# Two-layer hybrid encoder: rotary grouped attention, then gated linear attention

A Trainium2 kernel in Tile, and a series of changes to it. Each change is traced through the code, then its result is given.

The kernel keeps activations as a high and a low F32R part in `uh` and `ul`, and the main projections sum three matmuls (high-high, high-low, low-high) per contraction block into a PSUM tile. Layer 0 runs attention over 512 tokens plus 16 meta tokens and stores the gated heads in `og_d`; layer 1 runs gated linear attention and adds residuals. The layer-0 output projection is a Winograd scheme with seven half-size products per pair of output blocks: `sums_of` builds the input combinations `T1` to `T4`, `Pair` builds the weight sums, and `pair_products` recombines the results into `y_d`. A small `Clock` decides where side work is traced between matmuls. Tile derives all semaphores from the traced accesses, and the tile pools limit how many buffers of a tag are live.

## The inputs

The reference program's inputs, by name, type and shape:

~~~text
x: float32 [1, 512, 2048]
meta_tokens: float32 [16, 2048]
pre_norm: float32 [2, 2048]
post_norm: float32 [2, 2048]
attn_w_in: float32 [1, 2048, 6144]
attn_q_norm: float32 [1, 128]
attn_k_norm: float32 [1, 128]
attn_w_out: float32 [1, 2048, 2048]
gla_w_in: float32 [1, 2048, 6176]
gla_gk_up: float32 [1, 2, 16, 1024]
gla_gk_bias: float32 [1, 2, 1024]
gla_o_norm: float32 [1, 512]
gla_w_out: float32 [1, 2048, 2048]
~~~

## The kernel

This version passes the check below. Parts that the changes do not touch are left out, as marked.

~~~python
import heapq
from itertools import chain
from contextlib import ExitStack
import concourse.bass as bass
import concourse.tile as tile
from concourse import bass_utils, mybir
from concourse.masks import make_identity
from concourse._compat import with_exitstack
F32 = mybir.dt.float32
F32R = mybir.dt.float32r
I32 = mybir.dt.int32
AF = mybir.ActivationFunctionType
ALU = mybir.AluOpType
AX = mybir.AxisListType
PSUM = bass.MemoryType.PSUM
DRAM = bass.MemoryType.DRAM
P = 128
D = 2048
KT = D // P
SEQ = 512
META = 16
T = SEQ + META
HALF = T // 2
EPS = 1e-6
HALVES = ((0, HALF), (HALF, T))
REAL = ((0, SEQ),)
HEADS = 16
KV = 8
G_HEADS = 4
SCALE = 128 ** -0.5
AHEAD = 400
RAWS = 6
SLOTS = (2.8, 3.5, 3.5, 3.5, 3.5, 3.5, 3.5, 2.6)
class Clock:
    def __init__(self):
        self.t, self.n, self.heap = 0.0, 0, []
    def after(self, dt, fn):
        self.n += 1
        heapq.heappush(self.heap, (self.t + dt, self.n, fn))
    def pop(self):
        t, _, fn = heapq.heappop(self.heap)
        self.t = max(self.t, t)
        fn()
    def step(self, cost):
        end = self.t + cost
        while self.heap and self.heap[0][0] <= end:
            self.pop()
        self.t = max(self.t, end)
    def drive(self, gen):
        h = {"done": False}
        def go():
            try:
                dt = next(gen)
            except StopIteration:
                h["done"] = True
                return
            self.after(dt, go)
        self.after(0.0, go)
        return h
    def finish(self, *hs):
        while not all(h["done"] for h in hs):
            self.pop()
    def flush(self):
        while self.heap:
            self.pop()
@with_exitstack
def hybrid_encoder(
# ... lines 68 to 71 left out
):
    nc = tc.nc
    V, A, G, PE = nc.vector, nc.scalar, nc.gpsimd, nc.tensor
    clk = Clock()
    def pool(stack, name, bufs=1, **kw):
        return stack.enter_context(tc.tile_pool(name=name, bufs=bufs, reuse_waits="tile", **kw))
    const = pool(ctx, "const")
    scratch = pool(ctx, "scratch", space=DRAM)
    upool = pool(ctx, "upool")
    wpool = pool(ctx, "wpool", 3)
    ps_p = pool(ctx, "ps_p", 3, space=PSUM)
    h0_d = scratch.tile([KT, P, T], F32, name="h0_d")
    og_d = scratch.tile([KT, P, T], F32, name="og_d")
    h1_d = scratch.tile([4, P, D], F32, name="h1_d")
    with tc.high_priority():
        A.preload_act_table_set("natural_log_exp_and_others")
    ident = const.tile([P, P], F32, name="ident")
    make_identity(nc, ident)
    ones = const.tile([P, P], F32, name="ones")
    V.memset(ones, 1.0)
    ones_r = const.tile([P, P], F32R, name="ones_r")
    V.tensor_copy(ones_r, ones)
    rows = const.tile([P, P], F32, name="rows")
    rows0 = const.tile([KT, P], F32, name="rows0")
    G.memset(rows, 0.0)
    cols = const.tile([P, P], F32, name="cols")
    nc.sync.dma_start(out=rows0, in_=pre_norm[0].rearrange("(r p) -> r p", p=P))
    def col(i):
        return cols[:, i:i + 1]
    PRE, POST, BIAS, ONORM, QN, KN = 0, 32, 64, 80, 84, 85
    uh = upool.tile([P, KT, T], F32R, name="uh")
    ul = upool.tile([P, KT, T], F32R, name="ul")
    def split(hi, lo, src):
        A.copy(hi, src)
        V.tensor_tensor(lo, src, hi.bitcast(F32), op=ALU.subtract)
    def rsqrt_inplace(t):
        A.activation(t, t, AF.Ln)
        A.activation(t, t, AF.Exp, scale=-0.5)
    def sigmoid(o, g):
        A.activation(o, g, AF.Exp, scale=-1.0)
        A.activation(o, o, AF.Ln, bias=1.0)
        A.activation(o, o, AF.Exp, scale=-1.0)
    def weights(src, ahead=AHEAD, queue=nc.sync):
        n = src.shape[-1]
        with tc.high_priority(ahead):
            raw = wpool.tile([P, 1024], F32, tag="wraw", name="wraw", bufs=2)
            hi = wpool.tile([P, 1024], F32R, tag="whi", name="whi")
            lo = wpool.tile([P, 1024], F32R, tag="wlo", name="wlo")
            queue.dma_start(out=raw.rearrange("p (k n) -> p k n", n=n), in_=src)
            split(hi, lo, raw)
        return hi.rearrange("p (k n) -> p k n", n=n), lo.rearrange("p (k n) -> p k n", n=n)
    def three(ps, wh, wl, k, a, b, first, last):
        PE.matmul(ps, wh, uh[:, k, a:b], start=first, stop=False)
        PE.matmul(ps, wh, ul[:, k, a:b], start=False, stop=False)
        PE.matmul(ps, wl, uh[:, k, a:b], start=False, stop=last)
    def project(src, c0, parts, evac, last_k=None):
        ws = [weights(src[:, k0:k0 + 8, c0:c0 + P]) for k0 in (0, 8)]
        for a, b in parts:
            ps = ps_p.tile([P, 512], F32, tag="pp", name="pp")[:, :b - a]
            for k in range(KT):
                wh, wl = ws[k // 8]
                three(ps, wh[:, k % 8], wl[:, k % 8], k, a, b, k == 0, k == KT - 1)
                clk.step(3 * (b - a + 7) / 2400)
                if last_k and (a, b) == parts[-1]:
                    last_k(k)
            evac(ps, a, b)
    def group(srcs, accs, extra, ahead=AHEAD, halves=0, units=None):
        units = units or {}
        order = [(k, p) for p in (0, 1) for k in range(halves)] + [(k, None) for k in range(halves, KT)]
        for k, part in order:
            for i, (src, c0, n) in enumerate(srcs):
                nk = 1024 // n
                if k % nk == 0 and (i, k // nk) not in units:
                    units[i, k // nk] = weights(src[:, k:k + nk, c0:c0 + n], ahead)
            extra(k, part)
            for ps, i, off, a, b in accs:
                if part is not None and (a, b) != HALVES[part]:
                    continue
                wh, wl = units[i, k // (1024 // srcs[i][2])]
                kk = k % (1024 // srcs[i][2])
                three(ps, wh[:, kk, off:off + P], wl[:, kk, off:off + P], k, a, b, k == 0, k == KT - 1)
                clk.step(3 * (b - a + 7) / 2400)
    def split_neg(hi, lo, src):
        A.activation(hi, src, AF.Copy, scale=-1.0)
        V.scalar_tensor_tensor(lo, src, -1.0, hi.bitcast(F32), op0=ALU.mult, op1=ALU.subtract)
    def split_w(raw, ahead=AHEAD):
        with tc.high_priority(ahead):
            hi = wpool.tile([P, 1024], F32R, tag="whi", name="whi")
            lo = wpool.tile([P, 1024], F32R, tag="wlo", name="wlo")
            split(hi, lo, raw)
        return hi.rearrange("p (k n) -> p k n", n=P), lo.rearrange("p (k n) -> p k n", n=P)
    class Pair:
        def __init__(self, src, c0, rawp, ahead=2 * AHEAD):
            def load(i, j, t, q=nc.sync, **kw):
                c = c0 + i * P
                q.dma_start(out=t.rearrange("p (k n) -> p k n", n=P), in_=src[:, 8 * j:8 * j + 8, c:c + P], **kw)
            def add(i, j, t):
                with tc.high_priority(ahead):
                    load(i, j, t, G, accum_op=ALU.add)
            self.add = add
            with tc.high_priority(ahead):
                self.chain, self.a11 = [rawp.tile([P, 1024], F32, tag="sraw", name="sraw", bufs=RAWS) for _ in range(2)]
                self.a12, self.a22 = [wpool.tile([P, 1024], F32, tag="wraw", name="wraw", bufs=2) for _ in range(2)]
                load(1, 0, self.chain)
                load(0, 0, self.a11)
                load(0, 1, self.a12)
                load(1, 1, self.a22)
                load(1, 1, self.chain, G, accum_op=ALU.add)
        def weights(self, n):
            if n == 7:
                self.add(1, 0, self.a11)
            if n == 6:
                self.add(0, 0, self.chain)
            if n == 3:
                self.add(0, 1, self.chain)
            return split_w({1: self.a11, 7: self.a11, 2: self.a12, 4: self.a22}.get(n, self.chain))
    def product(w, u):
        (wh, wl), (bh, bl) = w, u
        ps = ps_p.tile([P, 512], F32, tag="pp", name="pp")[:, :HALF]
        for k in range(8):
            PE.matmul(ps, wh[:, k], bh[:, k], start=(k == 0), stop=False)
            PE.matmul(ps, wh[:, k], bl[:, k], start=False, stop=False)
            PE.matmul(ps, wl[:, k], bh[:, k], start=False, stop=(k == 7))
            clk.step(3 * (HALF + 14) / 2400)
        return ps
    w_in0 = attn_w_in[0].rearrange("(k p) n -> p k n", p=P)
    w_out0 = attn_w_out[0].rearrange("(k p) n -> p k n", p=P)
    w_in1 = gla_w_in[0].rearrange("(k p) n -> p k n", p=P)
    w_out1 = gla_w_out[0].rearrange("(k p) n -> p k n", p=P)
    TOK = [(t, t * P, P if t < 4 else META) for t in range(5)]
    l0 = ExitStack()
    ps0 = ExitStack()
    c0 = pool(l0, "c0")
    cos = c0.tile([P, T], F32, name="cos")
    sin = c0.tile([P, T], F32, name="sin")
    rrow = c0.tile([P, T], F32, name="rrow")
    erow = c0.tile([P, T], F32, name="erow")
    rcol = c0.tile([P, 5], F32, name="rcol")
    wk = pool(l0, "wk0", 2)
    def take(wcol):
        qw = wk.tile([P, T], F32, tag="qw", name="qw")
        sq = wk.tile([P, T], F32, tag="sq", name="sq", bufs=1)
        def evac(ps, a, b):
            A.activation(qw[:, a:b], ps, AF.Copy, scale=wcol)
            A.activation(sq[:, a:b], ps, AF.Square)
        return qw, sq, evac
    def rope(qw, sq, outs, ps_t):
        qs = wk.tile([P, T], F32, tag="qs", name="qs", bufs=1)
        for b in range(4):
            s = b ^ 1
            nc.sync.dma_start(out=qs[b * 32:b * 32 + 32, :], in_=qw[s * 32:s * 32 + 32, :])
        sh = wk.tile([P, T], F32R, tag="sh", name="sh", bufs=1)
        sl = wk.tile([P, T], F32R, tag="sl", name="sl", bufs=1)
# ... lines 225 to 228 left out
        def late():
            for a, b in HALVES:
                ps = ps_t.tile([P, 512], F32, tag="t", name="ssq")[:, :b - a]
                PE.matmul(ps, ones_r, sh[:, a:b], start=True, stop=False)
                PE.matmul(ps, ones_r, sl[:, a:b], start=False, stop=True)
                V.scalar_tensor_tensor(f[:, a:b], ps, 1.0 / P, erow[:, a:b], op0=ALU.mult, op1=ALU.add)
            rsqrt_inplace(f)
            V.tensor_tensor(qw, qw, qs, op=ALU.add)
            V.tensor_tensor(qw, qw, f, op=ALU.mult)
            for hi, lo, a, b in outs:
                split(hi, lo, qw[:, a:b])
        clk.after(3.7, late)
    def qk_tiles():
        kh = wk.tile([P, T], F32R, tag="kh", name="kh")
        kl = wk.tile([P, T], F32R, tag="kl", name="kl")
        qh = wk.tile([P, 2 * T], F32R, tag="qh", name="qh")
        ql = wk.tile([P, 2 * T], F32R, tag="ql", name="ql")
        outs = ([(kh, kl, 0, T)], [(qh[:, :T], ql[:, :T], 0, T)],
                [(qh[:, Q1:], ql[:, Q1:], 0, SEQ), (qh[:, T:Q1], ql[:, T:Q1], SEQ, T)])
        return (qh, ql, kh, kl), outs
    Q1 = T + META
    st = ExitStack()
# ... lines 251 to 254 left out
    xt = sp.tile([P, 4, D], F32, name="xt")
    xm = sp.tile([META, D], F32, name="xm")
    xs = [xt[:, t] for t in range(4)] + [xm]
    x_v = x[0].rearrange("(t p) d -> p t d", p=P)
    def load_x(c, n):
        nc.sync.dma_start(out=xt[:, :, c:c + n], in_=x_v[:, :, c:c + n])
    load_x(0, 256)
    unit0 = {(0, 0): weights(w_in0[:, 0:8, 2048:2048 + P], 0), (1, 0): weights(w_in0[:, 0:4, 0:256], 0, nc.gpsimd)}
    accs, banks = [], []
    for i, (si, off) in enumerate(((0, 0), (1, 0), (1, P))):
        for j, (a, b) in enumerate(HALVES):
            n = 2 * i + j
            if n < 3:
                ps = ps_p.tile([P, 512], F32, tag="pp", name="pp")
            else:
                ps = ps_g.tile([P, 512], F32, name=f"g{n}")
# ... lines 271 to 273 left out
    with tc.high_priority():
        ct = accs[-1][0]
        PE.transpose(ct[:, :KT], rows0, ident[:KT, :KT])
        pre0 = sp.tile([P, KT], F32, name="pre0")
        A.copy(pre0, ct[:, :KT])
    vec = ((pre_norm, 0, 32), (post_norm, 32, 32), (gla_gk_bias, 64, 16), (gla_o_norm, 80, 4),
           (attn_q_norm, 84, 1), (attn_k_norm, 85, 1))
    for src, r0, n in vec:
        flat = src.rearrange("a b c -> (a b c)") if len(src.shape) == 3 else src.rearrange("a b -> (a b)")
        nc.gpsimd.dma_start(out=rows[r0:r0 + n, :], in_=flat.rearrange("(r p) -> r p", p=P))
    def meta():
        mt = ps_t.tile([P, 512], F32, tag="t", name="mt")[:, :KT * META].rearrange("p (k m) -> p k m", m=META)
        for k in range(KT):
            PE.transpose(mt[:, k], xm[:, k * P:(k + 1) * P], ident[:META, :META])
        h0m = sp.tile([P, KT, META], F32, name="h0m")
        V.tensor_copy(h0m, mt)
        nc.gpsimd.dma_start(out=h0_d[:, :, SEQ:].rearrange("k p m -> p k m"), in_=h0m)
        um = sp.tile([P, KT, META], F32, name="um")
        V.tensor_tensor(um, h0m, pre0.unsqueeze(2).broadcast_to([P, KT, META]), op=ALU.mult)
        split(uh[:, :, SEQ:], ul[:, :, SEQ:], um)
    ss = sp.tile([P, 5], F32, name="ss")
    ssq = sp.tile([P, 5, 4], F32, name="ssq")
    V.memset(ssq, 1.0)
    def start_k(k):
        pt = ps_t.tile([P, 512], F32, tag="t", name="pt")
# ... lines 299 to 301 left out
        V.scalar_tensor_tensor(ul[:, k, :SEQ], pt, pre0[:, k:k + 1], uh[:, k, :SEQ].bitcast(F32),
                               op0=ALU.mult, op1=ALU.subtract)
        h0 = s2.tile([P, SEQ], F32, tag="h0", name="h0", bufs=6)
        A.copy(h0, pt)
        nc.gpsimd.dma_start(out=h0_d[k][:, :SEQ], in_=h0)
        if k >= 6:
            for _ in range(2):
                square(*todo.pop(0))
    todo = [(q, t) for q in range(4) for t in range(5)]
    def square(q, t):
        n, c = TOK[t][2], q * 512
        junk = s2.tile([P, 512], F32, tag="h0", name="junk", bufs=6)
        V.scalar_tensor_tensor(junk[:n], xs[t][:, c:c + 512], 1.0, xs[t][:, c:c + 512],
                               op0=ALU.mult, op1=ALU.mult, accum_out=ssq[:n, t, q:q + 1])
    accs.sort(key=lambda acc: acc[3])
    def start(k, _):
        for at, c, n in ((0, 256, 256), (0, 512, 512), (2, 1024, 512), (5, 1536, 512)):
            if at == k:
                load_x(c, n)
                if c == 256:
                    nc.sync.dma_start(out=xm, in_=meta_tokens)
        if k == 0:
            start_k(0)
            clk.after(0.9, meta)
        if k + 1 < KT:
            start_k(k + 1)
    group([(w_in0, 2048, P), (w_in0, 0, 256)], accs, start, 0, units=unit0)
    ct = ps_t.tile([P, 512], F32, tag="t", name="ct")
# ... lines 330 to 332 left out
    def taken(i):
        qw, sq, evac = take(col(QN if i else KN))
        for j, ps, a, b in banks:
            if j == i:
                evac(ps, a, b)
        return qw, sq
# ... lines 339 to 343 left out
    for t, c, n in TOK:
        dg = s2.tile([P, P], F32, tag="dg", name="dg")
        V.tensor_scalar(dg, ident, ss[:, t:t + 1], None, op0=ALU.mult)
        mrow = ps_t.tile([P, 512], F32, tag="t", name="mrow")[:, :n]
# ... lines 348 to 362 left out
    NP = 3
    REP = 80
    pn_bufs = [pb.tile([P, T + REP], F32, name=f"pn{i}") for i in range(NP)]
    for t in pn_bufs:
        G.memset(t, 0.0)
    vm_bufs = [pb.tile([REP, P], F32R, name=f"vm{i}") for i in range(2)]
# ... lines 369 to 371 left out
    def values(g):
        vh = wa.tile([P, 4, P], F32R, tag="vh", name="vh")
        vl = wa.tile([P, 4, P], F32R, tag="vl", name="vl")
        vm = vm_bufs[g % 2]
        vt = wa.tile([P, T], F32, tag="vt", name="vt", bufs=1)
        project(w_in0, 3072 + g * P, HALVES, lambda ps, a, b: A.copy(vt[:, a:b], ps))
        def late():
            ps = ps_t.tile([P, 512], F32, tag="t", name="vps")
# ... lines 380 to 386 left out
            pm = ps_t.tile([P, 512], F32, tag="t", name="vpm")[:META, :P]
# ... lines 388 to 395 left out
    def qkv(g):
        qk, outs = qk_tiles()
        for i, c in enumerate((2048 + g * P, 2 * g * P, (2 * g + 1) * P)):
            qw, sq, evac = take(col(KN if i == 0 else QN))
            project(w_in0, c, HALVES, evac)
            rope(qw, sq, outs[i], ps_t)
        return qk, values(g)
    def gate(h, last_k=None):
        gr = wa.tile([P, T], F32, tag="gr", name="gr", bufs=1)
        project(w_in0, 4096 + h * P, HALVES,
                lambda ps, a, b: V.tensor_tensor(gr[:, a:b], ps, rrow[:, a:b], op=ALU.mult), last_k)
        gs = wa.tile([P, T], F32, tag="gs", name="gs", bufs=2)
        sigmoid(gs, gr)
        G.tensor_tensor(gs, gs, gr, op=ALU.mult)
        return gs
    def softmax(n, qh, ql, kh, kl):
        s = ps_s.tile([P, 2, 512], F32, tag="s", name="s")[:n, :, :HALF]
# ... lines 413 to 416 left out
        mx = wa.tile([P, 1], F32, tag="mx", name="mx")[:n]
        sm = wa.tile([P, 1], F32, tag="sm", name="sm")[:n]
# ... lines 419 to 428 left out
    def transposed(pn, n, puts):
        pt = ps_t.tile([P, 512], F32, tag="t", name="pT").rearrange("p (t q) -> p t q", t=4)
        for t in range(4):
            PE.transpose(pt[:, t, :n], pn[:, t * P:(t + 1) * P], ident[:n, :n])
        pm = ps_t.tile([P, 512], F32, tag="t", name="pTm")[:REP]
        PE.transpose(pm[:, :n], pn[:, T:], ident[:n, :n])
        for (ph, pl, pmt), qc, c, m in puts:
            A.copy(ph[:, :, c:c + m], pt[:, :, qc:qc + m])
            V.tensor_tensor(pl[:, :, c:c + m], pt[:, :, qc:qc + m], ph[:, :, c:c + m].bitcast(F32), op=ALU.subtract)
            A.copy(pmt[:, c:c + m], pm[:, qc:qc + m])
            V.tensor_tensor(pmt[64:, c:c + m], pm[64:, qc:qc + m], pmt[64:, c:c + m].bitcast(F32), op=ALU.subtract)
    def p_tiles():
        ph = wa.tile([P, 4, 272], F32R, tag="ph", name="ph")
        pl = wa.tile([P, 4, 272], F32R, tag="pl", name="pl")
        pmt = wa.tile([REP, 272], F32R, tag="pmt", name="pmt")
        return ph, pl, pmt
    def weighted(pts, c, n, vv, o_sb):
        ph, pl, pmt = pts
        vh, vl, vm = vv
        o = ps_o.tile([P, 512], F32, tag="o", name="o")[:, :n]
        for t in range(4):
            PE.matmul(o, vh[:, t, :], ph[:, t, :n], start=(t == 0), stop=False)
            PE.matmul(o, vh[:, t, :], pl[:, t, :n], start=False, stop=False)
            PE.matmul(o, vl[:, t, :], ph[:, t, :n], start=False, stop=False)
        PE.matmul(o, vm, pmt[:, :n], start=False, stop=True)
        A.copy(o_sb[:, c:c + n], o)
    def attention(qk, vv, o_sb, slot):
        qh, ql, kh, kl = qk
# ... lines 457 to 468 left out
        for item in todo + [None]:
            if item is not None:
                n, c, puts, ends, fresh = item
                pn = softmax(n, qh[:, c:c + n], ql[:, c:c + n], kh, kl)
            yield slot / 2
            if prev is not None:
                n_, _, puts_, ends_, fresh_ = prev[0]
                if fresh_:
# ... lines 477 to 481 left out
            yield slot / 2
            prev = (item, pn) if item is not None else None
        yield 0.0
    def o_tiles():
        return [wa.tile([P, T], F32, tag="o", name="o_sb", bufs=4) for _ in range(2)]
# ... lines 487 to 504 left out
    slots = [wk.tile([P, T], F32, tag=tag, name="ogr", **kw) for tag, kw in
             (("qw", {}), ("qw", {}), ("qs", dict(bufs=1)), ("sq", dict(bufs=1)))]
    slots.append(wa.tile([P, T], F32, tag="vt", name="ogr", bufs=1))
    slots = [t[:, a:b] for t in slots for a, b in HALVES]
    NS = len(slots)
    def load_a(k):
        if k < 14:
            nc.sync.dma_start(out=slots[k % NS], in_=og_d[k][:, :HALF])
    def reload_a(k):
        if k < 14:
            og = slots[k % NS]
        else:
            og = o_sb[k - 14]
            V.tensor_tensor(og, og, last_gs[k - 14], op=ALU.mult)
            nc.gpsimd.dma_start(out=og_d[k], in_=og)
            og = og[:, :HALF]
        split(uh[:, k, :HALF], ul[:, k, :HALF], og)
        load_a(k + NS)
    for k in range(NS):
        load_a(k)
    last_gs.append(gate(15, lambda k: reload_a(k - 2) if 2 <= k < 10 else None))
    NX = 4
    def half_weights(m, j):
        return weights(w_out0[:, 8 * j:8 * j + 8, m * P:(m + 1) * P])
    B11, B21 = [(uh[:, k:k + 8, :HALF], ul[:, k:k + 8, :HALF]) for k in (0, 8)]
    B22, T1 = [(uh[:, k:k + 8, HALF:], ul[:, k:k + 8, HALF:]) for k in (8, 0)]
    early = []
    for i in range(3):
        early.append(product(half_weights(2 * i, 0), B11))
        for k in (8 + 2 * i, 9 + 2 * i):
            reload_a(k)
# ... lines 536 to 545 left out
    acc = arp.tile([P, T], F32, name="acc")
    r0 = arp.tile([P, T], F32, name="r0")
    so = ExitStack()
    sop = pool(so, "sop", side="right")
    so2 = pool(so, "so2", 2, side="right")
    T2, T3, T4 = [tuple(sop.tile([P, 8, HALF], F32R, name=f"t{i}{w}") for w in "hl") for i in (2, 3, 4)]
    y_d = scratch.tile([KT, P, T], F32, name="y_d")
    def sums_of(j):
        o1 = so2.tile([P, T], F32, tag="og", name="o1")
        o2 = so2.tile([P, T], F32, tag="og", name="o2")
        nc.sync.dma_start(out=o1, in_=og_d[j])
        nc.sync.dma_start(out=o2, in_=og_d[j + 8])
        (b11, b12), (b21, b22) = [[o[:, a:b] for a, b in HALVES] for o in (o1, o2)]
        d1, d2, d3, d4 = [so2.tile([P, HALF], F32, tag=f"d{i}", name=f"d{i}", bufs=1) for i in range(4)]
        G.tensor_tensor(d1, b12, b11, op=ALU.subtract)
        G.tensor_tensor(d2, d1, b22, op=ALU.subtract)
        G.tensor_tensor(d3, b22, b12, op=ALU.subtract)
        G.tensor_tensor(d4, d2, b21, op=ALU.add)
        split(B22[0][:, j], B22[1][:, j], b22)
        split_neg(T1[0][:, j], T1[1][:, j], d1)
        split(T2[0][:, j], T2[1][:, j], d2)
        split(T3[0][:, j], T3[1][:, j], d3)
        split_neg(T4[0][:, j], T4[1][:, j], d4)
    p1s, ys = {}, {}
    def piece():
        return so2.tile([P, HALF], F32, tag="y", name="y", bufs=NX + 6)
    def take_p1(i, ps):
        p1s[i] = so2.tile([P, HALF], F32, tag="p1", name="p1", bufs=NX)
        A.copy(p1s[i], ps)
    def take_c11(i, ps):
        ys[2 * i, 0] = piece()
        V.tensor_tensor(ys[2 * i, 0], ps, p1s[i], op=ALU.add)
    todo0 = list(range(8))
    for i in range(3):
        take_p1(i, early[i])
    for i in range(3, NX):
        take_p1(i, product(half_weights(2 * i, 0), B11))
        sums_of(todo0.pop(0))
    for i in range(NX):
        take_c11(i, product(half_weights(2 * i, 1), B21))
        for j in [todo0.pop(0) for _ in range(-(-len(todo0) // (NX - i)))]:
            sums_of(j)
    def done(m, j, first=False, last=None):
        a, b = HALVES[j]
        y = ys.pop((m, j))
        if first:
            A.activation(acc[:, a:b], y, AF.Square)
        elif last is None:
            sq = so2.tile([P, HALF], F32, tag="sq", name="sq", bufs=2)
            A.activation(sq, y, AF.Square)
            G.tensor_tensor(acc[:, a:b], acc[:, a:b], sq, op=ALU.add)
        else:
            sq = so2.tile([P, HALF], F32, tag=f"d{m % 2 + 2 * j}", name="sql", bufs=1)
            A.activation(sq, y, AF.Square)
            last.append(sq)
        nc.gpsimd.dma_start(out=y_d[m][:, a:b], in_=y)
    def mean_rsqrt(row, parts, a, b):
        ps = ps_t.tile([P, 512], F32, tag="t", name="ssq")[:, :b - a]
        for i, p in enumerate(parts):
            PE.matmul(ps, ones, p, start=(i == 0), stop=(i == len(parts) - 1))
        V.tensor_scalar(row[:, a:b], ps, 1.0 / D, EPS, op0=ALU.mult, op1=ALU.add)
        rsqrt_inplace(row[:, a:b])
    def residual(k, a, b):
        if a == 0:
            hs[k] = t2.tile([P, T], F32, tag="hk", name="hk", bufs=10)
            nc.sync.dma_start(out=hs[k], in_=y_d[k])
            h0s[k] = t2.tile([P, T], F32, tag="h0", name="h0", bufs=6)
            nc.sync.dma_start(out=h0s[k], in_=h0_d[k])
        h, hi = hs[k][:, a:b], uh[:, k, a:b]
        V.scalar_tensor_tensor(h, h, col(POST + k), r0[:, a:b], op0=ALU.mult, op1=ALU.mult)
        (G if k % 2 else V).tensor_tensor(h, h, h0s[k][:, a:b], op=ALU.add)
        A.activation(hi, h, AF.Copy, scale=col(PRE + KT + k))
        V.scalar_tensor_tensor(ul[:, k, a:b], h, col(PRE + KT + k), hi.bitcast(F32), op0=ALU.mult, op1=ALU.subtract)
        if k == 0:
            A.activation(acc[:, a:b], h, AF.Square)
        else:
            sq = t2.tile([P, T], F32, tag="sq1", name="sq1")[:, :b - a]
            A.activation(sq, h, AF.Square)
            G.tensor_tensor(acc[:, a:b], acc[:, a:b], sq, op=ALU.add)
    def pair_products(i, last):
        pr = Pair(w_out0, 2 * i * P, so2)
        if i >= NX:
            take_p1(i, product(pr.weights(1), B11))
            take_c11(i, product(pr.weights(2), B21))
        u2, u3, u4, p5 = [so2.tile([P, HALF], F32, tag=f"u{n}", name=f"u{n}", bufs=1) for n in (2, 3, 4, 5)]
        A.copy(p5, product(pr.weights(5), T1))
        V.tensor_tensor(u2, product(pr.weights(6), T2), p1s[i], op=ALU.add)
        V.tensor_tensor(u4, u2, p5, op=ALU.add)
        ps = product(pr.weights(7), T3)
        V.tensor_tensor(u3, ps, u2, op=ALU.add)
        y = ys[2 * i + 1, 1] = piece()
        V.scalar_tensor_tensor(y, ps, -1.0, u4, op0=ALU.mult, op1=ALU.subtract)
        sa, sb = ([], []) if last else (None, None)
        done(2 * i + 1, 1, i == 0, sb)
        ps = product(pr.weights(4), T4)
        y = ys[2 * i + 1, 0] = piece()
        V.scalar_tensor_tensor(y, ps, -1.0, u3, op0=ALU.mult, op1=ALU.subtract)
        done(2 * i, 0, i == 0, sa)
        done(2 * i + 1, 0, False, sa)
        if last:
            clk.after(1.2, lambda: mean_rsqrt(r0, [acc[:, :HALF], *sa], 0, HALF))
        ps = product(pr.weights(3), B22)
        y = ys[2 * i, 1] = piece()
        V.tensor_tensor(y, ps, u4, op=ALU.add)
        done(2 * i, 1, False, sb)
        if last:
            mean_rsqrt(r0, [acc[:, HALF:], *sb], HALF, T)
    NA, NB = 2, 6
    hs, h0s = {}, {}
    tasks = [(k, a, b) for a, b in HALVES for k in range(NB)] + [(k, 0, T) for k in range(NB, KT)]
    def ahead(n):
        for _ in range(n):
            if tasks:
                residual(*tasks.pop(0))
    for i in range(8):
        pair_products(i, i == 7)
# ... lines 662 to 665 left out
    r1col = c1.tile([P, 5], F32, name="r1col")
    lrs = [c1.tile([80, T], F32R, name=f"lr{d}") for d in range(2)]
    ups = c1.tile([80, 2, 1024], F32R, name="ups")
    kf = c1.tile([P, 2, T], F32, name="kf")
    qf = c1.tile([P, 2, SEQ], F32, name="qf")
    t2 = pool(tr, "t2", 2)
    tp = pool(tr, "tp")
    ahead(NA)
    wr = tp.tile([P, KT, 32], F32, name="wr")
    nc.gpsimd.dma_start(out=wr, in_=w_in1[:, :, 6144:6176])
    wl = tp.tile([P, KT, P], F32R, name="wl")
# ... lines 677 to 679 left out
    ur = tp.tile([16, 2, 1024], F32, name="ur")
    nc.gpsimd.dma_start(out=ur, in_=gla_gk_up[0].rearrange("d r n -> r d n"))
    for t in lrs + [ups]:
        G.memset(t.bitcast(F32), 0.0)
    A.copy(ups[0:16], ur)
    A.copy(ups[64:80], ur)
    V.tensor_tensor(ups[32:48], ur, ups[0:16].bitcast(F32), op=ALU.subtract)
    fold = tp.tile([P, 64], F32, name="fold")
    for r in (0, 64):
        V.tensor_copy(fold[r:r + 64], ident[r:r + 64, r:r + 64])
    accs1, banks1 = [], []
    for i in range(2):
        for a, b in HALVES:
            ps = ps_g.tile([P, 512], F32, tag="g", name="g")[:, :b - a]
            accs1.append((ps, 0, i * P, a, b))
            banks1.append((i, ps, a, b))
    plr = [(ps_p.tile([P, 512], F32, tag="pp", name="plr")[:, :b - a], a, b) for a, b in HALVES]
    def low_rank(k, part):
        ahead(1)
        for ps, a, b in plr[slice(None) if part is None else slice(part, part + 1)]:
            PE.matmul(ps, wl[:, k, :], uh[:, k, a:b], start=(k == 0), stop=False)
            PE.matmul(ps, wl[:, k, :], ul[:, k, a:b], start=False, stop=(k == KT - 1))
        if part == 0:
            return
        ps = (ps_p.tile([P, 512], F32, tag="pp", name="ht") if k % 2 else
              ps_t.tile([P, 512], F32, tag="t", name="ht"))
        for t in range(4):
            PE.transpose(ps[:, t * P:(t + 1) * P], hs[k][:, t * P:(t + 1) * P], ident)
        hb = t2.tile([P, 512], F32, tag="hb", name="hb")
        A.copy(hb, ps)
        nc.sync.dma_start(out=h1_d[:, :, k * P:(k + 1) * P].rearrange("t p c -> p t c"),
                            in_=hb.rearrange("p (t c) -> p t c", t=4))
    group([(w_in1, 1024, 256)], accs1, low_rank, halves=NB)
    for a, b in HALVES:
        mean_rsqrt(r1row, [acc[:, a:b]], a, b)
    def take_k(i, ps, a, b):
        V.tensor_tensor(kf[:, i, a:b], ps, r1row[:, a:b], op=ALU.mult)
    def take_q(i, ps, a, b):
        V.scalar_tensor_tensor(qf[:, i, a:b], ps, 1.0 / 16, r1row[:, a:b], op0=ALU.mult, op1=ALU.mult)
    lt = tp.tile([P, T], F32, name="lt")
# ... lines 720 to 724 left out
    for a, b in HALVES:
        ps = ps_t.tile([P, 512], F32, tag="t", name="lrf")[:64, :b - a]
        PE.matmul(ps, fold, lt[:, a:b], start=True, stop=True)
        for d in range(2):
            pd, t = ps[d * 32:d * 32 + 16], lrs[d]
            A.copy(t[0:16, a:b], pd)
            A.copy(t[32:48, a:b], pd)
            V.tensor_tensor(t[64:80, a:b], pd, t[d * 32:d * 32 + 16, a:b].bitcast(F32), op=ALU.subtract)
    for t, c, n in TOK:
        ps = ps_t.tile([P, 512], F32, tag="t", name="rt")[:n, :P]
# ... lines 735 to 745 left out
    mask_f = cg.tile([P, P], F32, name="mask_f")
    mask_b = cg.tile([P, P], F32, name="mask_b")
    G.affine_select(out=mask_f, in_=ones, pattern=[[1, P]], compare_op=ALU.is_ge, fill=0.0, base=0, channel_multiplier=-1)
    G.affine_select(out=mask_b, in_=ones, pattern=[[-1, P]], compare_op=ALU.is_gt, fill=0.0, base=0, channel_multiplier=1)
    am = [cg.tile([80, 256], F32R, name=f"am{i}") for i in range(2)]
    vm = cg.tile([80, 512], F32R, name="vm")
    for t in am + [vm]:
        G.memset(t.bitcast(F32), 0.0)
    bf = c2.tile([P, 2, T], F32, name="bf")
    bb = c2.tile([P, 2, SEQ], F32, name="bb")
    cf = cg.tile([P, 2, 5, 2], F32, name="cf")
    cb = cg.tile([P, 2, 4, 2], F32, name="cb")
    vh = cg.tile([P, 4, 512], F32R, name="vh")
    vl = cg.tile([P, 4, 512], F32R, name="vl")
    gs = cg.tile([P, 4, SEQ], F32, name="gs")
    ah = [cg.tile([P, 4, 256], F32R, name=f"ah{i}") for i in range(2)]
    al = [cg.tile([P, 4, 256], F32R, name=f"al{i}") for i in range(2)]
    V.memset(bb[:, :, 0:1], 0.0)
    MID = 64
    def gates(h):
        one = ones[:, 0:1].broadcast_to([P, SEQ])
        for d in range(2):
            parts = HALVES if d == 0 else REAL
            n = T if d == 0 else SEQ
            for i in range(2):
                z = g2.tile([P, T], F32, tag="z", name="z", bufs=1)[:, :n]
                e = g2.tile([P, T], F32, tag="e", name="e", bufs=1)[:, :n]
                for a, b in parts:
                    ps = ps_m.tile([P, 512], F32, tag="m", name="pz")[:, :b - a]
# ... lines 775 to 780 left out
                A.activation(e, e, AF.Ln, bias=1.0)
                V.scalar_tensor_tensor(z, z, 0.0, e, op0=ALU.min, op1=ALU.subtract)
                if d == 0:
                    V.tensor_tensor_scan(bf[:, i, :SEQ], one, z[:, :SEQ], 0.0, op0=ALU.mult, op1=ALU.add)
                    V.tensor_tensor_scan(bf[:, i, SEQ:], one[:, :META], z[:, SEQ:], 0.0, op0=ALU.mult, op1=ALU.add)
                else:
                    V.tensor_tensor_scan(bb[:, i, 1:], one[:, 1:], z[:, :SEQ - 1], 0.0, op0=ALU.mult, op1=ALU.add)
# ... lines 788 to 794 left out
    def decayed(src, b, cc, j, sgn, c, n, what):
        full = {"q": 256, "k": P, "km": META}[what]
        e = g2.tile([P, 2, full], F32, tag=f"e{what}", name=f"e{what}")[:, :, :n]
# ... lines 798 to 804 left out
        hi = g2.tile([P, 2, full], F32R, tag=f"h{what}", name=f"h{what}")[:, :, :n]
        lo = g2.tile([P, 2, full], F32R, tag=f"l{what}", name=f"l{what}")[:, :, :n]
        split(hi, lo, e)
        return hi, lo
    def matmuls(ps, kk, qq):
        for i in range(2):
            PE.matmul(ps, kk[0][:, i], qq[0][:, i], start=(i == 0), stop=False)
            PE.matmul(ps, kk[0][:, i], qq[1][:, i], start=False, stop=False)
            PE.matmul(ps, kk[1][:, i], qq[0][:, i], start=False, stop=(i == 1))
    def scores(slot):
# ... lines 815 to 826 left out
        for item in todo + [None]:
# ... lines 828 to 836 left out
            if prev is not None:
                (half_, d_, j_, c_, n_, last_), (kk, qq) = prev
                if d_ == "m":
                    ps = ps_s.tile([P, 512], F32, tag="s", name="sm")[:META, :256]
# ... lines 841 to 844 left out
                else:
                    ps = ps_s.tile([P, 512], F32, tag="s", name="ss")[:, c_ - 256 * half_:c_ - 256 * half_ + n_]
                    matmuls(ps, kk, qq)
                    pend[d_] = ps
                    if last_:
                        f, b = pend.pop("f", None), pend.pop("b", None)
                        src = f if b is None else b
                        if f is not None and b is not None:
                            at = g2.tile([P, 256], F32, tag="at", name="at", bufs=1)
# ... lines 854 to 863 left out
    def outputs(h, slot):
        for half in range(2):
            i0 = half * 256
            ogs = [g2.tile([P, 2, 256], F32, tag="eq", name="og") for _ in range(2)]
            acc = g2.tile([P, 512], F32, tag="acc", name="acc", bufs=1)
            for d2 in range(2):
                o = ps_o.tile([P, 2, 256], F32, tag="o", name="o")
# ... lines 871 to 882 left out
                else:
                    sq = g2.tile([P, T], F32, tag="e", name="sq", bufs=1)[:, :512]
# ... lines 885 to 889 left out
            ps = ps_m.tile([P, 512], F32, tag="m", name="sso")[:, :256]
            yield 1.0
            PE.matmul(ps, ones, acc[:, :256], start=True, stop=True)
            r = g2.tile([P, 256], F32, tag="r", name="r", bufs=1)
# ... lines 894 to 903 left out
    def value_tile(h, i):
        vt = g2.tile([P, T], F32, tag="vt", name="vt", bufs=1)
        project(w_in1, 2048 + h * 512 + i * P, HALVES, lambda ps, a, b: A.copy(vt[:, a:b], ps))
        dv = slice(i * P, (i + 1) * P)
        def late():
            ps = ps_m.tile([P, 512], F32, tag="m", name="vps")
            for t in range(4):
                PE.transpose(ps[:, t * P:(t + 1) * P], vt[:, t * P:(t + 1) * P], ident)
            for t in range(4):
                pst = ps[:, t * P:(t + 1) * P]
                A.activation(vh[:, t, dv], pst, AF.Copy, scale=r1col[:, t:t + 1])
                V.scalar_tensor_tensor(vl[:, t, dv], pst, r1col[:, t:t + 1], vh[:, t, dv].bitcast(F32),
                                       op0=ALU.mult, op1=ALU.subtract)
        def later():
            pm = ps_m.tile([P, 512], F32, tag="m", name="vpm")[:META, :P]
            PE.transpose(pm, vt[:, SEQ:T], ident)
            rm = r1col[:META, 4:5]
            A.activation(vm[0:META, dv], pm, AF.Copy, scale=rm)
            A.activation(vm[64:64 + META, dv], pm, AF.Copy, scale=rm)
            V.scalar_tensor_tensor(vm[32:32 + META, dv], pm, rm, vm[0:META, dv].bitcast(F32),
                                   op0=ALU.mult, op1=ALU.subtract)
        clk.after(1.4, late)
        clk.after(6, later)
    def gate_tile(h, i, last_k=None):
        gr = acc[:, :SEQ]
        project(w_in1, 4096 + h * 512 + i * P, REAL,
                lambda ps, a, b: V.tensor_tensor(gr, ps, r1row[:, a:b], op=ALU.mult), last_k)
        sigmoid(gs[:, i], gr)
        V.scalar_tensor_tensor(gs[:, i], gs[:, i], col(ONORM + i), gr, op0=ALU.mult, op1=ALU.mult)
    EARLY1 = 5
    wp = [bf[:, 0, :SEQ], bf[:, 1, :SEQ], bb[:, 0], bb[:, 1]]
    def load_og1(k):
        if k < 12:
            nc.sync.dma_start(out=slots1[k % len(slots1)], in_=og_d[k][:, :SEQ])
    def reload1(k):
        split(uh[:, k, :SEQ], ul[:, k, :SEQ], slots1[k % len(slots1)])
        load_og1(k + len(slots1))
    for h in range(G_HEADS):
# ... lines 942 to 954 left out
        for i in range(4):
            if h == G_HEADS - 1 and i == 3:
                clk.finish(sc)
                slots1 = [kf[:, 0, :SEQ], kf[:, 1, :SEQ], qf[:, 0], qf[:, 1]]
                slots1.append(g2.tile([P, T], F32, tag="z", name="ogr", bufs=1)[:, :SEQ])
                slots1.append(g2.tile([P, T], F32, tag="vt", name="ogr", bufs=1)[:, :SEQ])
# ... lines 961 to 989 left out
    banks = [ps_p.tile([P, 512], F32, tag="pp", name="pp") for _ in range(3)]
    banks.append(ps_s.tile([P, 512], F32, tag="s", name="pf"))
# ... lines 992 to 995 left out
    h1 = [fp.tile([P, D], F32, name=f"h1_{t}") for t in range(4)]
    y = [fp.tile([P, D], F32, name=f"y{t}") for t in range(4)]
    for t in range(4):
        nc.gpsimd.dma_start(out=h1[t], in_=h1_d[t])
    ss = fp.tile([P, 4, 4], F32, name="ss")
    rt = fp.tile([P, 4], F32, name="rt")
    def take_y(n, t, ps):
        ns = slice(n * 512, (n + 1) * 512)
        junk = f2.tile([P, 512], F32, tag="junk", name="junk")
        A.activation(junk, ps, AF.Square, accum_out=ss[:, t, n:n + 1])
        if n == 3:
            V.reduce_sum(rt[:, t:t + 1], ss[:, t], axis=AX.X)
            V.tensor_scalar(rt[:, t:t + 1], rt[:, t:t + 1], 1.0 / D, EPS, op0=ALU.mult, op1=ALU.add)
        V.tensor_tensor(y[t][:, ns], ps, wp[n], op=ALU.mult)
    def finish_token(t, ps):
        take_y(3, t, ps)
        r = rt[:, t:t + 1]
        rsqrt_inplace(r)
        for n in range(4):
            ns = slice(n * 512, (n + 1) * 512)
            V.scalar_tensor_tensor(y[t][:, ns], y[t][:, ns], r, h1[t][:, ns], op0=ALU.mult, op1=ALU.add)
            nc.sync.dma_start(out=out[0, t * P:(t + 1) * P, ns], in_=y[t][:, ns])
# ... lines 1018 to 1020 left out
    for n, own in ((1, (s_, o_, o_, m_)), (2, (p_, p_, p_, s_)), (3, (s_, o_, o_, m_))):
        banks = [p.tile([P, 512], F32, tag=tag, name="f") for p, tag in own]
# ... lines 1023 to 1027 left out
_INS = ['x', 'meta_tokens', 'pre_norm', 'post_norm', 'attn_w_in', 'attn_q_norm', 'attn_k_norm', 'attn_w_out',
        'gla_w_in', 'gla_gk_up', 'gla_gk_bias', 'gla_o_norm', 'gla_w_out']
_OUTS = [((1, SEQ, D), 'float32')]
def _rope_tables():
    import numpy as np
    pos = np.arange(SEQ)
    inv = np.float32(10000.0) ** (-np.arange(0, 64, 2, dtype=np.float32) / np.float32(64))
    ang = np.zeros((P, T), np.float32)
    d = np.arange(P)
    axis = np.where((d < 64)[:, None], (pos // 64)[None, :], (pos % 64)[None, :]).astype(np.float32)
    ang[:, :SEQ] = axis * inv[d % 32][:, None]
    sign = np.where(d % 64 < 32, -1.0, 1.0).astype(np.float32)[:, None]
    return np.cos(ang).astype(np.float32), (np.sin(ang) * sign).astype(np.float32)
def kernel(**inputs):
# ... lines 1042 to 1050 left out
    for name, a in given:
        arrays[f"in_{name}_dram"] = a
        args.append(nc.dram_tensor(f"in_{name}_dram", a.shape, _mybir.dt.from_np(a.dtype), kind="ExternalInput").ap())
    for i, (shape, dtype) in enumerate(_OUTS):
        dt = _mybir.dt.from_np(_np.dtype(dtype))
        args.append(nc.dram_tensor(f"out_{i}_dram", shape, dt, kind="ExternalOutput").ap())
# ... lines 1057 to 1061 left out
~~~

## The check

Each version is built for the chip and then run in the instruction-level simulator with its race detector on. The run must end, and the outputs must be finite and agree with the reference within bounds. A version can fail by a data race (a PSUM bank conflict among them), a semaphore race, a deadlock, NaN or inf, wrong values, a read of memory that it has not written, or a refusal by the build. The simulator fills memory that was never written with NaN and refuses most reads of bytes that still belong to an earlier tile. Tile gives a tile its slot at its first write; tiles of one tag take their slots in the order in which the code first writes them, while other ready work may be reordered; a deadlock over slots is found when the kernel is built.

## Change 1, to the kernel above

~~~diff
--- before.py
+++ after.py
@@ -162,29 +162,43 @@
         return hi.rearrange("p (k n) -> p k n", n=P), lo.rearrange("p (k n) -> p k n", n=P)
     class Pair:
         def __init__(self, src, c0, rawp, ahead=2 * AHEAD):
-            def load(i, j, t, q=nc.sync, **kw):
-                c = c0 + i * P
-                q.dma_start(out=t.rearrange("p (k n) -> p k n", n=P), in_=src[:, 8 * j:8 * j + 8, c:c + P], **kw)
-            def add(i, j, t):
-                with tc.high_priority(ahead):
-                    load(i, j, t, G, accum_op=ALU.add)
-            self.add = add
-            with tc.high_priority(ahead):
-                self.chain, self.a11 = [rawp.tile([P, 1024], F32, tag="sraw", name="sraw", bufs=RAWS) for _ in range(2)]
-                self.a12, self.a22 = [wpool.tile([P, 1024], F32, tag="wraw", name="wraw", bufs=2) for _ in range(2)]
-                load(1, 0, self.chain)
-                load(0, 0, self.a11)
-                load(0, 1, self.a12)
-                load(1, 1, self.a22)
-                load(1, 1, self.chain, G, accum_op=ALU.add)
+            self.src, self.c0, self.rawp, self.ahead, self.raw = src, c0, rawp, ahead, {}
+        def block(self, i, j):
+            if (i, j) not in self.raw:
+                with tc.high_priority(self.ahead):
+                    t = (wpool.tile([P, 1024], F32, tag="wraw", name="wraw", bufs=2) if j else
+                         self.rawp.tile([P, 1024], F32, tag="sraw", name="sraw", bufs=RAWS))
+                    c = self.c0 + i * P
+                    nc.sync.dma_start(out=t.rearrange("p (k n) -> p k n", n=P), in_=self.src[:, 8 * j:8 * j + 8, c:c + P])
+                self.raw[i, j] = t
+            return self.raw[i, j]
+        def sums(self):
+            a11, a21, a22 = self.block(0, 0), self.block(1, 0), self.block(1, 1)
+            with tc.high_priority(self.ahead):
+                self.s1 = self.rawp.tile([P, 1024], F32, tag="sraw", name="s1", bufs=RAWS)
+                G.tensor_tensor(self.s1, a21, a22, op=ALU.add)
+                G.tensor_tensor(a21, a11, a21, op=ALU.add)
+            self.block(0, 1)
         def weights(self, n):
+            if n == 1:
+                return split_w(self.block(0, 0))
+            if n == 6:
+                a11 = self.block(0, 0)
+                with tc.high_priority(self.ahead):
+                    G.tensor_tensor(a11, a11, self.s1, op=ALU.add)
+                return split_w(a11)
+            if n == 2:
+                return split_w(self.block(0, 1))
             if n == 7:
-                self.add(1, 0, self.a11)
-            if n == 6:
-                self.add(0, 0, self.chain)
-            if n == 3:
-                self.add(0, 1, self.chain)
-            return split_w({1: self.a11, 7: self.a11, 2: self.a12, 4: self.a22}.get(n, self.chain))
+                return split_w(self.block(1, 0))
+            if n == 5:
+                return split_w(self.s1)
+            if n == 4:
+                return split_w(self.block(1, 1))
+            a12 = self.block(0, 1)
+            with tc.high_priority(self.ahead):
+                G.tensor_tensor(a12, a12, self.block(0, 0), op=ALU.add)
+            return split_w(a12)
     def product(w, u):
         (wh, wl), (bh, bl) = w, u
         ps = ps_p.tile([P, 512], F32, tag="pp", name="pp")[:, :HALF]
@@ -624,26 +638,28 @@
             G.tensor_tensor(acc[:, a:b], acc[:, a:b], sq, op=ALU.add)
     def pair_products(i, last):
         pr = Pair(w_out0, 2 * i * P, so2)
+        pr.sums()
         if i >= NX:
             take_p1(i, product(pr.weights(1), B11))
+        u2, u3, u4 = [so2.tile([P, HALF], F32, tag=f"u{n}", name=f"u{n}", bufs=1) for n in (2, 3, 4)]
+        V.tensor_tensor(u2, product(pr.weights(6), T2), p1s[i], op=ALU.add)
+        if i >= NX:
             take_c11(i, product(pr.weights(2), B21))
-        u2, u3, u4, p5 = [so2.tile([P, HALF], F32, tag=f"u{n}", name=f"u{n}", bufs=1) for n in (2, 3, 4, 5)]
-        A.copy(p5, product(pr.weights(5), T1))
-        V.tensor_tensor(u2, product(pr.weights(6), T2), p1s[i], op=ALU.add)
-        V.tensor_tensor(u4, u2, p5, op=ALU.add)
-        ps = product(pr.weights(7), T3)
-        V.tensor_tensor(u3, ps, u2, op=ALU.add)
-        y = ys[2 * i + 1, 1] = piece()
-        V.scalar_tensor_tensor(y, ps, -1.0, u4, op0=ALU.mult, op1=ALU.subtract)
-        sa, sb = ([], []) if last else (None, None)
-        done(2 * i + 1, 1, i == 0, sb)
+        V.tensor_tensor(u3, product(pr.weights(7), T3), u2, op=ALU.add)
         ps = product(pr.weights(4), T4)
         y = ys[2 * i + 1, 0] = piece()
         V.scalar_tensor_tensor(y, ps, -1.0, u3, op0=ALU.mult, op1=ALU.subtract)
+        sa = [] if last else None
         done(2 * i, 0, i == 0, sa)
         done(2 * i + 1, 0, False, sa)
         if last:
             clk.after(1.2, lambda: mean_rsqrt(r0, [acc[:, :HALF], *sa], 0, HALF))
+        ps = product(pr.weights(5), T1)
+        y = ys[2 * i + 1, 1] = piece()
+        V.scalar_tensor_tensor(y, ps, -1.0, u3, op0=ALU.mult, op1=ALU.subtract)
+        V.tensor_tensor(u4, ps, u2, op=ALU.add)
+        sb = [] if last else None
+        done(2 * i + 1, 1, i == 0, sb)
         ps = product(pr.weights(3), B22)
         y = ys[2 * i, 1] = piece()
         V.tensor_tensor(y, ps, u4, op=ALU.add)
~~~

`Pair` now loads each weight block once on demand and forms the sums with `G.tensor_tensor` instead of accumulating DMAs, and `pair_products` takes the products in a new order with `u3` and `u4` recombined. Two things are to be checked: whether every reader of `a11`, `a21` and `a12` gets the value meant for it around the in-place sums, and whether the new combinations still yield the four output pieces.

In `sums`, `G.tensor_tensor(self.s1, a21, a22, op=ALU.add)` reads A21 before `G.tensor_tensor(a21, a11, a21, op=ALU.add)` turns that tile into A11+A21; a11 is still A11 there. For `i >= NX`, `weights(1)` splits A11 before `weights(6)` adds `s1` into it, and `weights(2)` splits A12 before `weights(3)` adds a11, by then A11+A21+A22. Tile holds each in-place write behind its earlier traced readers, whatever the priority. One pair needs three of six `sraw` slots and two of two `wraw` slots, so its tiles fit, and by the order above every reader gets its value.

`sums_of` gives T1 = b11-b12, T2 = b12-b11-b22, T3 = b22-b12, T4 = b11+b22-b12-b21. So `u2` = P6+P1 = A11(b12-b22)+(A21+A22)(b12-b11-b22), and `u3` = P7+u2 = -A21·b11+A22(b12-b11-b22).

Then -P4-u3 = A21·b11+A22·b21, -P5-u3 = A21·b12+A22·b22, and P3+u2+P5 = A11·b12+A12·b22. `take_c11` supplies P1+P2. All four pieces are exact, and `done` runs once for each.

Verdict: it passes the check.

Result: the version passed the check.

## Change 2, on top of change 1

~~~diff
--- before.py
+++ after.py
@@ -594,11 +594,12 @@
         take_p1(i, early[i])
     for i in range(3, NX):
         take_p1(i, product(half_weights(2 * i, 0), B11))
-        sums_of(todo0.pop(0))
+        sums_of(i - 3)
     for i in range(NX):
         take_c11(i, product(half_weights(2 * i, 1), B21))
-        for j in [todo0.pop(0) for _ in range(-(-len(todo0) // (NX - i)))]:
-            sums_of(j)
+        sums_of(i + NX - 3)
+        if i == 2:
+            sums_of(7)
     def done(m, j, first=False, last=None):
         a, b = HALVES[j]
         y = ys.pop((m, j))
~~~

The `todo0.pop(0)` distribution of `sums_of` calls in the two preparation loops is replaced by indices computed from `i` and `NX`, with one explicit `sums_of(7)`. Two things are to be checked: whether `og_d[7]` and `og_d[15]` are written before `sums_of(7)` reads them at `i == 2`, and whether the calls cover every `j` from 0 to 7 before `T1` to `T4` and `B22` are read.

`for k in range(NS): load_a(k)` with `NS` = 10 already reads `og_d[7]`. `reload_a` stores `og_d[15]` ahead of the split that fills row 15 of `uh`, the last row of `B21`, and `product(half_weights(2 * i, 1), B21)` multiplies that row from `i` = 0. `sums_of(7)` at `i == 2` is traced after both, so its loads are held behind the stores. The first place holds.

`NX` is 4. The first loop runs only for `i` = 3 and calls `sums_of(0)`. The second runs `i` = 0 to 3, where `i + NX - 3` is 1, 2, 3, 4, and adds 7. The indices 5 and 6 never occur, and only `sums_of` writes `T2`, `T3` and `T4`.

Pair 0 skips the `i >= NX` lines, so its first product is `product(pr.weights(6), T2)`. At `k` = 5 the matmul reads `T2[0][:, 5]`, which has no writer; the bytes still belong to an earlier tile and the read is refused. Rows 5 and 6 of `T1` and `B22` are stale in `uh` too, but those products come later. A chip would multiply the stale bytes into the result.

Verdict: it reads memory that it has not written, or goes out of bounds.

Result: the version read memory that it had not written, or went out of bounds.

~~~text
RuntimeError: Attempt to read data for sbuf tensor t2h_9647 (id: 840) accessed memory that's potentially conflicting with
  - vl_7123 (line 388, id: 642)
~~~

## Change 3, to the kernel above

~~~diff
--- before.py
+++ after.py
@@ -575,16 +575,16 @@
     def take_c11(i, ps):
         ys[2 * i, 0] = piece()
         V.tensor_tensor(ys[2 * i, 0], ps, p1s[i], op=ALU.add)
-    todo0 = list(range(8))
     for i in range(3):
         take_p1(i, early[i])
     for i in range(3, NX):
         take_p1(i, product(half_weights(2 * i, 0), B11))
-        sums_of(todo0.pop(0))
+        sums_of(i - 3)
     for i in range(NX):
         take_c11(i, product(half_weights(2 * i, 1), B21))
-        for j in [todo0.pop(0) for _ in range(-(-len(todo0) // (NX - i)))]:
-            sums_of(j)
+        sums_of(i + NX - 3)
+        if i == 2:
+            sums_of(7)
     def done(m, j, first=False, last=None):
         a, b = HALVES[j]
         y = ys.pop((m, j))
@@ -640,10 +640,17 @@
         ps = product(pr.weights(4), T4)
         y = ys[2 * i + 1, 0] = piece()
         V.scalar_tensor_tensor(y, ps, -1.0, u3, op0=ALU.mult, op1=ALU.subtract)
+        sa = [] if last else None
         done(2 * i, 0, i == 0, sa)
         done(2 * i + 1, 0, False, sa)
         if last:
             clk.after(1.2, lambda: mean_rsqrt(r0, [acc[:, :HALF], *sa], 0, HALF))
+        ps = product(pr.weights(5), T1)
+        y = ys[2 * i + 1, 1] = piece()
+        V.scalar_tensor_tensor(y, ps, -1.0, u3, op0=ALU.mult, op1=ALU.subtract)
+        V.tensor_tensor(u4, ps, u2, op=ALU.add)
+        sb = [] if last else None
+        done(2 * i + 1, 1, i == 0, sb)
         ps = product(pr.weights(3), B22)
         y = ys[2 * i, 1] = piece()
         V.tensor_tensor(y, ps, u4, op=ALU.add)
~~~

The `todo0` list gives way to computed `sums_of` indices, and `pair_products` gains a block after product 4 that takes product 5, writes `ys[2 * i + 1, 1]` and `u4`, and calls `done`. Two things are to be checked: whether `sums_of` runs for every `j` from 0 to 7 with `NX = 4`, and whether `self.chain` holds the sum product 5 needs at each `weights(5)` call.

With `NX = 4` the loop `range(3, NX)` has one trip, `i` = 3, which calls `sums_of(0)`. The next loop calls `sums_of(i + NX - 3)` for 1, 2, 3 and 4, and `sums_of(7)` at `i == 2`. That is six calls for eight rows: 5 and 6 are missing, and no other line writes `T2`, `T3` or `T4`.

Pair 0 begins with `product(pr.weights(5), T1)`. `T1` is a view of `uh`, whose rows 5 and 6 still hold the layer-0 projection input, so this product is silently wrong. The next is `product(pr.weights(6), T2)`: at `k` = 5 it reads `T2[0][:, 5]`, a row that nothing has written. Its bytes still belong to an earlier tile, and the simulator refuses the read. On a chip stale data would enter the sum.

The chain is a second fault. It is A21+A22 at the first `weights(5)`, but `weights(6)` adds A11, so the new `weights(5)` after product 4 splits A11+A21+A22. That call lies behind the refused read in pair 0.

Verdict: it reads memory that it has not written, or goes out of bounds.

Result: the version read memory that it had not written, or went out of bounds.

~~~text
RuntimeError: Attempt to read data for sbuf tensor t2h_9647 (id: 840) accessed memory that's potentially conflicting with
  - vl_7123 (line 374, id: 642)
~~~

## Change 4, to the kernel above

~~~diff
--- before.py
+++ after.py
@@ -644,6 +644,12 @@
         done(2 * i + 1, 0, False, sa)
         if last:
             clk.after(1.2, lambda: mean_rsqrt(r0, [acc[:, :HALF], *sa], 0, HALF))
+        ps = product(pr.weights(5), T1)
+        y = ys[2 * i + 1, 1] = piece()
+        V.scalar_tensor_tensor(y, ps, -1.0, u3, op0=ALU.mult, op1=ALU.subtract)
+        V.tensor_tensor(u4, ps, u2, op=ALU.add)
+        sb = [] if last else None
+        done(2 * i + 1, 1, i == 0, sb)
         ps = product(pr.weights(3), B22)
         y = ys[2 * i, 1] = piece()
         V.tensor_tensor(y, ps, u4, op=ALU.add)
~~~

A block is added to `pair_products` after product 4 that takes product 5, writes `ys[2 * i + 1, 1]` and `u4` from it, and calls `done` with a new `sb`. Two things are to be checked: whether `self.chain` holds the sum that `T1` must multiply at every `weights(5)` call, and whether each output piece enters `acc` exactly once.

`Pair` loads A21 into `self.chain` and accumulates A22, so the first `weights(5)` splits A21+A22. `weights(6)` then runs `self.add(0, 0, self.chain)`. The added `weights(5)` follows products 6, 7 and 4 and precedes `weights(3)`, so it splits A11+A21+A22, and its product with T1 = b11-b12 is P5+A11(b11-b12).

The correct -P5-u3 would be A21·b12+A22·b22. The new `ys[2 * i + 1, 1]` is short of it by A11(b11-b12), and `done` stores it over the good piece in `y_d`. The rewritten `u4` is too large by the same term, and `V.tensor_tensor(y, ps, u4, op=ALU.add)` carries that into `ys[2 * i, 1]`. In all eight pairs, both pieces of the second half are wrong.

`done(2 * i + 1, 1, i == 0, sb)` now stands twice per pair. At `i` = 0 the second Square overwrites `acc`, and at `i` = 7 the fresh `sb` drops the first entry. For `i` = 1 to 6 both squares are added, so the second half of `r0` is wrong as well. `residual` passes both errors on to the output.

Verdict: it gives wrong values.

Result: the version gave wrong values.

~~~text
output 0 (1, 512, 2048): relative error 5.414e-01 (under 2e-2 is asked for); farthest at (0, 459, 277): -2.6576454639434814 for 4.95356559753418
~~~
